# A change to a kernel

A Trainium2 kernel in Tile. Each change is traced through the code before it is run; then its result is given, and at the end why.

## The inputs

From the reference program:

~~~python
D_MODEL = 1024
BATCH = 1
SEQ = 1024
DEPTH = 2
N_A_LAYERS = DEPTH // 2
N_B_LAYERS = DEPTH - N_A_LAYERS
SSM_GROUP = 16
SSM_GROUPS = D_MODEL // SSM_GROUP
SSM_STATE = 64
DT_MIN = 0.001
DT_MAX = 0.1
HEAD_DIM = 64
HEADS_PER_GROUP = D_MODEL // HEAD_DIM
DILATED_GROUPS = ((128, 1), (512, 4), (2048, 16))
N_DIL = len(DILATED_GROUPS)
BAND = DILATED_GROUPS[0][0] // DILATED_GROUPS[0][1]
MAX_DIL = max(d for _, d in DILATED_GROUPS)
ATT_WIDTH = N_DIL * HEADS_PER_GROUP * HEAD_DIM
MERGED_WIDTH = HEADS_PER_GROUP * HEAD_DIM
NEG_BIG = -1e30
REL_BUCKETS = 32
REL_MAX_DIST = 2048
D_FF = 2816
CONV_WIDTH = 3
DN_ALPHA = (2.0 * DEPTH) ** 0.25
DN_BETA = (8.0 * DEPTH) ** -0.25
LN_EPS = 1e-5
kernel_name = 'yoco_s5_dilated_attn_deepnorm_trunk'
~~~

The reference program's inputs, by name, type and shape:

~~~text
x: float32 [1, 1024, 1024]
s5_lam_re: float32 [1, 64, 64]
s5_lam_im: float32 [1, 64, 64]
s5_log_dt: float32 [1, 64]
s5_b_re: float32 [1, 64, 64, 16]
s5_b_im: float32 [1, 64, 64, 16]
s5_c_re: float32 [1, 64, 16, 64]
s5_c_im: float32 [1, 64, 16, 64]
s5_d: float32 [1, 64, 16]
s5_w_glu: float32 [1, 1024, 1024]
s5_b_glu: float32 [1, 1024]
s5_w_out: float32 [1, 1024, 1024]
attn_w_kv: float32 [1024, 6144]
attn_w_q: float32 [1, 1024, 3072]
attn_w_out: float32 [1, 1024, 1024]
rel_bias: float32 [32, 48]
ffn_w_up: float32 [2, 1024, 5632]
ffn_conv_w: float32 [2, 3, 5632]
ffn_conv_b: float32 [2, 5632]
ffn_w_down: float32 [2, 2816, 1024]
ln_gain: float32 [2, 2, 1024]
ln_bias: float32 [2, 2, 1024]
~~~

## The kernel

This version passes the check below. Parts that the changes do not touch are left out, as marked.

~~~python
import math
from contextlib import ExitStack
import numpy as np
import concourse.bass as bass
import concourse.tile as tile
from concourse import mybir
from concourse.bass import ds, ts
F32 = mybir.dt.float32
F32R = mybir.dt.float32r
I32 = mybir.dt.int32
AF = mybir.ActivationFunctionType
ALU = mybir.AluOpType
# ... lines 13 to 15 left out
P = 128
D = 1024
T = 1024
# ... lines 19 to 23 left out
class Pool:
    def __init__(self, net, pool, bufs):
        self.net, self.pool, self.bufs = net, pool, bufs
    def tile(self, shape, dt, tag, name=None):
        bufs = self.bufs[tag] if tag in self.bufs else self.bufs["other"]
        return self.pool.tile(shape, dt, tag=tag, name=self.net.nm(name or tag), bufs=bufs)
class Net:
    def __init__(self, tc, ctx, a, out):
        self.tc, self.nc, self.a, self.out = tc, tc.nc, a, out
        self.ctx = ctx
        self.n = 0
    def pool(self, name, ctx=None, space=None, **bufs):
        kw = {} if space is None else {"space": space}
        p = (ctx or self.ctx).enter_context(self.tc.tile_pool(name=name, bufs=1, **kw))
        return Pool(self, p, bufs)
# ... lines 39 to 41 left out
    def persistent(self):
        nc, tc = self.nc, self.tc
        self.cp = self.pool("cp", other=1)
        self.ident = self.cp.tile([P, P], F32, "ident")
        self.lnT = self.cp.tile([P, 4, 2, KT], F32, "lnT")
        self.small = self.pool("small", other=3, fac=8)
# ... lines 48 to 50 left out
    def weight_pools(self, nw, nraw):
        self.rawp = self.pool("rawp", raw=nraw)
        self.wp = self.pool("wp", w=nw)
    def wload(self, src, pool=None, tag="w"):
        nc = self.nc
        pool = pool or self.wp
        raw = self.rawp.tile([P, D], F32, "raw", "raw")
        nc.sync.dma_start(raw[:], src)
        hi = pool.tile([P, D], F32R, tag, "wh")
        lo = pool.tile([P, D], F32R, tag, "wl")
        self.split(raw[:], hi[:], lo[:])
        return hi, lo
    def split(self, x, hi, lo, eng=None):
        nc = self.nc
        nc.scalar.copy(hi, x)
        (eng or nc.vector).tensor_tensor(out=lo, in0=x, in1=hi.bitcast(F32), op=ALU.subtract)
# ... lines 67 to 73 left out
    def type1(self, ps, w, xT, halves=(0, 1)):
# ... lines 75 to 81 left out
    def ln_stats(self, acc):
        nc, sp = self.nc, self.small
        st = sp.tile([P, 2, 6], F32, "st")
        for h in range(2):
            nc.vector.bn_stats(out=st[:, h, :], in_=acc[:, h * 512 : h * 512 + 512])
        mv = sp.tile([P, 2], F32, "mv")
        nc.vector.bn_aggr(out=mv[:], in_=st[:])
        v = sp.tile([P, 1], F32, "v")
        nc.vector.tensor_scalar(out=v[:], in0=mv[:, 1:2], scalar1=EPS, scalar2=None, op0=ALU.add)
        s = sp.tile([P, 1], F32, "s")
        nc.scalar.activation(s[:], v[:], AF.Sqrt)
        r = sp.tile([P, 1], F32, "r")
        nc.vector.reciprocal(r[:], s[:])
        t = sp.tile([P, 1], F32, "t")
        nc.vector.scalar_tensor_tensor(out=t[:], in0=r[:], scalar=r[:], in1=v[:], op0=ALU.mult, op1=ALU.mult)
        nc.vector.tensor_scalar(out=t[:], in0=t[:], scalar1=-0.5, scalar2=1.5, op0=ALU.mult, op1=ALU.add)
        r2 = sp.tile([P, 1], F32, "r2")
        nc.vector.tensor_tensor(out=r2[:], in0=r[:], in1=t[:], op=ALU.mult)
        return mv, r2
    def ln_apply(self, acc):
        mv, r = self.ln_stats(acc)
        self.nc.vector.tensor_scalar(
            out=acc[:], in0=acc[:], scalar1=mv[:, 0:1], scalar2=r[:], op0=ALU.subtract, op1=ALU.mult
        )
    def ln_affine(self, acc, gb, eng):
        eng.tensor_tensor(out=acc[:], in0=acc[:], in1=gb[0][:], op=ALU.mult)
        eng.tensor_tensor(out=acc[:], in0=acc[:], in1=gb[1][:], op=ALU.add)
    def ln_final(self, acc, gb, tt):
        nc = self.nc
        mv, r = self.ln_stats(acc)
        nc.vector.scalar_tensor_tensor(
            out=acc[:], in0=acc[:], scalar=mv[:, 0:1], in1=gb[0][:], op0=ALU.subtract, op1=ALU.mult
        )
        if tt < 6:
            nc.scalar.mul(acc[:], acc[:], r[:])
# ... lines 117 to 121 left out
    def load_gb(self, pool, i, tag="x"):
        r = []
        for j in range(2):
            t = pool.tile([P, D], F32, tag, "gb")
            self.nc.sync.dma_start(t[:], self.a["ln"][i, j : j + 1, :].broadcast_to([P, D]))
            r.append(t)
        return r
    def to_T(self, accs, hf, li, xp, tmp):
        nc = self.nc
        res = []
        for k in range(KT):
            ps = self.psp.tile([P, 512], F32, "tp")
# ... lines 134 to 136 left out
            if k % 2 == 0:
                two = tmp[0].tile([P, 2, 512], F32, tmp[1], "tmp")
# ... lines 139 to 147 left out
    def ffn(self, l, accs, hT, xp, wd_pool, first_half, after):
# ... lines 149 to 154 left out
        def start(ft, halves=(0, 1)):
            w = self.wload(a["w_up"][l, ft])
            ps = self.psp.tile([P, T], F32, "mm", "up")
            self.type1(ps, w, hT, halves)
            return w, ps
        def up(f):
# ... lines 161 to 182 left out
            hi = xp.tile([P, T], F32R, "x", "ah")
            lo = xp.tile([P, T], F32R, "x", "al")
            self.split(vf, hi[:], lo[:])
            return hi, lo
        def load_down(c, pool, tag):
            return [self.wload(a["w_down"][l, f], pool=pool, tag=tag) for f in c]
        def down(ws, aT, first, last):
            for tt in range(8):
                ps = self.psp.tile([P, D], F32, "mm", "dn")
                sl = slice(tt * P, tt * P + P)
                for i, (w, x) in enumerate(zip(ws, aT)):
                    ah, al = x[0][:, sl], x[1][:, sl]
                    for (l_, wi) in ((ah, 0), (ah, 1), (al, 0)):
                        for h in range(2):
                            nc.tensor.matmul(
                                ps[:, h * 512 : h * 512 + 512], l_, w[wi][:, h * 512 : h * 512 + 512],
                                start=(i == 0 and l_ is ah and wi == 0),
                                stop=(i == len(ws) - 1 and l_ is al),
# ... lines 201 to 214 left out
        for i in range(nch):
            c = list(range(i * CH, i * CH + CH))
            aT = [up(f) for f in c]
            if i == nch - 1:
                ws = load_down(prev[0], wd_pool, "wd") + load_down(c, self.xp, "x")
                down(ws, prev[1] + aT, first=False, last=True)
# ... lines 221 to 223 left out
NG = 3
LB = 384
def bias_onehot():
    oh = np.zeros((64, NG, LB), np.float32)
    for g, dil in enumerate((1, 4, 16)):
# ... lines 229 to 239 left out
def t5_bucket(dist):
# ... lines 241 to 243 left out
    dd = np.float32(max(dist, 1))
    large = exact + int(np.array(np.log(dd / exact) / math.log(2048 / exact) * (32 - exact)).astype(np.int64))
    return min(large, 31)
def attn_bias_rows(net, pool, ps1):
# ... lines 248 to 253 left out
    net.brow = net.dp.tile([NG, 16, LB], F32, name="brow")
    for g in range(NG):
        raw = pool.tile([P, 2, 512], F32, "s", "oh")
        nc.sync.dma_start(raw[0:64, 0, 0:LB], a["onehot"][:, g])
        ps = ps1.tile([P, 512], F32, "t", "bps")
        nc.tensor.matmul(ps[0:32, 0:LB], rb[:, g, :], raw[0:64, 0, 0:LB], start=True, stop=True)
        nc.scalar.copy(raw[0:16, 1, 0:LB], ps[0:16, 0:LB])
        nc.sync.dma_start(net.brow[g], raw[0:16, 1, 0:LB])
def attn_bias(net):
    net.bscr = []
    for g in range(NG):
        scr = net.dp.tile([16, P, LB], F32, name=f"bscr{g}")
        net.nc.gpsimd.dma_start(scr[:], net.brow[g].unsqueeze(1).broadcast_to([16, P, LB]))
        net.bscr.append(scr)
def skew(scr, h0, q0, qstep, nq):
    ap = scr[:]
    off = ap.offset + h0 * P * LB + q0 * (LB - 1) + 127
    return bass.AP(ap.tensor, off, [[qstep * (LB - 1), nq], [P * LB, 2], [1, 256]])
def tok_cols(xh, g, j):
    if g == 0:
        q = (j % 4) * P
        return slice(q, q + P)
    return slice(j // 2, 512, 4)
def tile_half(g, j):
    return j // 4 if g == 0 else j % 2
def value_tile(net, blk, j, hT, ws, ps, st):
    nc, g = net.nc, blk // 2
    hf = tile_half(g, j)
    for k in range(KT):
        x = hT[k][hf]
        cols = tok_cols(x, g, j)
        wh, wl = (w[:, (k % 2) * 512 : (k % 2) * 512 + 512] for w in ws[k // 2])
        net.mm3(ps, x[:, 0, cols], x[:, 1, cols], wh, wl, k == 0, k == KT - 1)
    (nc.scalar.copy if j % 2 else nc.vector.tensor_copy)(st.rearrange("p a b -> p (a b)"), ps)
    h0 = 4 * (blk % 2)
    nc.sync.dma_start(net.vscr[g, h0 : h0 + 4, :, j, :].rearrange("h p c -> p h c"), st)
def values_first(net, hT, pool):
    net.vscr = net.dp.tile([NG, 8, P, 8, P], F32, name="vscr")
    ws = [net.wload(net.a["w_v"][0, i], **({"pool": pool, "tag": "x"} if i == 3 else {})) for i in range(4)]
    for j in range(4):
        ps = net.psp.tile([P, T], F32, "mm", "v0")
        st = pool.tile([P, 8, P], F32, "x", "vs")
        value_tile(net, 0, j, hT, ws, ps[:, 0:512], st[:, 0:4])
    return ws[:3]
def attention(net, hT, ap, ws):
    nc = net.nc
    net.evn = 0
    for blk in range(2 * NG):
        if blk:
            ws = [net.wload(net.a["w_v"][blk, i], **({"pool": ap, "tag": "q"} if i < 3 else {})) for i in range(4)]
        else:
            ws = ws + [net.wload(net.a["w_v"][0, 3], pool=ap, tag="q")]
        for j in range(8) if blk else range(4, 8):
            ps = net.psA.tile([P, 512], F32, "mm", "v")
            st = ap.tile([P, 4, P], F32, "pt", "vs")
            value_tile(net, blk, j, hT, ws, ps[:], st[:])
    net.oscr = net.dp.tile([8, P, T], F32, name="oscr")
    nxt = Pair(net, 0, hT, ap)
    nxt.proj(0)
    for hp in range(8):
        pair = nxt
        for g in range(NG):
            if g:
                pair.proj(g)
            pair.scores(g)
        if hp < 7:
            nxt = Pair(net, hp + 1, hT, ap)
            nxt.proj(0)
        oT = pair.output()
    row = [[net.xp.tile([P, 2, 512], F32R, "x", "gT") for k in range(KT)] for _ in range(2)]
    for k in range(KT):
        if k < 7:
            raw = net.rawp.tile([P, T], F32, "raw", "oraw")
            nc.sync.dma_start(raw[:], net.oscr[k])
        else:
            raw = oT
        for hf in range(2):
            x = row[hf][k]
            net.split(raw[:, hf * 512 : hf * 512 + 512], x[:, 0, :], x[:, 1, :], nc.gpsimd if k < 7 else nc.vector)
    return [[row[hf][k] for hf in range(2)] for k in range(KT)]
def proj(net, w, hT, g, isq, ap):
    nc = net.nc
    wh = w[0][:].rearrange("p (k c) -> p k c", k=KT)
    wl = w[1][:].rearrange("p (k c) -> p k c", k=KT)
    X = [ap.tile([P, T], F32R, "q", "qs") for _ in range(2)]
    kl = None if isq else [ap.tile([P, T], F32R, "q", "kl") for _ in range(2)]
    for hf in range(2):
        sl = slice(hf * 512, hf * 512 + 512)
        ps = net.psA.tile([P, 512], F32, "mm", "qk")
# ... lines 343 to 369 stand in the diff
        nc = net.nc
        self.net, self.hp, self.hT, self.ap = net, hp, hT, ap
        self.qk = {}
        self.bt = ap.tile([P, NG, 2, 256], F32, "bt", "bt")
        for r in range(4):
            nc.sync.dma_start(self.bt[32 * r : 32 * r + 32, 0], skew(net.bscr[0], 2 * hp, r, 4, 32))
        for g in (1, 2):
            nc.sync.dma_start(self.bt[:, g], skew(net.bscr[g], 2 * hp, 0, 1, P))
    def proj(self, g):
        net, hp = self.net, self.hp
        self.qk[g] = [
# ... lines 381 to 387 stand in the diff
            self.st1 = sp.tile([P, 2, 2, 8], F32, "st1", "st1")
            self.st4 = sp.tile([P, 2, 2, 8], F32, "st4", "st4")
            self.mg = sp.tile([P, 2, 2, 8], F32, "mg", "mg")
        p1, p4, st1, mg = self.p1, self.p4, self.st1, self.mg
        q, k = self.qk[g]
        def ttr(out, s, b, m):
            nc.vector.tensor_tensor_reduce(
                out=out, in0=s, in1=b, scale=1.0, scalar=-3.0e38, op0=ALU.add, op1=ALU.max, accum_out=m
            )
        def smm(out, h, qs, ks):
            qx, kv = q[0][h], [k[0][h][:], k[1][h][:]]
            if isinstance(ks, int):
                kv = [x.rearrange("p (n r q) -> p n r q", n=2, r=4)[:, :, ks, :] for x in kv]
            else:
                kv = [x[:, ks] for x in kv]
            for i in range(2):
                nc.tensor.matmul(out, qx[:, qs], kv[i], start=(i == 0), stop=(i == 1))
        for h in range(2):
            if g == 0:
                for j in range(4):
                    ps = net.psS.tile([P, 512], F32, "s", "s")
                    for t in range(2):
                        n = 2 * j + t
                        lo = 128 if n == 0 else 0
                        o = ps[:, 256 * t + lo : 256 * t + 256]
                        smm(o, h, slice(n * P, n * P + P), slice((n - 1) * P + lo, n * P + P))
                    for t in range(2):
                        n = 2 * j + t
                        lo = 128 if n == 0 else 0
                        ttr(p1[h][:, n, lo:], ps[:, 256 * t + lo : 256 * t + 256], bt[:, 0, h, lo:], st1[:, h, 0, n : n + 1])
                nm = sp.tile([P, 8], F32, "nm1", "nm1")
                nc.vector.tensor_scalar(out=nm[:], in0=st1[:, h, 0], scalar1=-1.0, scalar2=None, op0=ALU.mult)
                for n in range(8):
                    x = p1[h][:, n, 128 if n == 0 else 0 :]
                    nc.scalar.activation(x, x, AF.Exp, bias=nm[:, n : n + 1], accum_out=st1[:, h, 1, n : n + 1])
            else:
                ps = net.psS.tile([P, 512], F32, "s", "s")
                for r in range(4):
                    sl = slice(r * P, r * P + P)
                    smm(ps[:, r * P : r * P + P], h, sl, sl)
                for r in range(4):
                    ttr(p4[h][:, r, (g - 1) * P : g * P], ps[:, r * P : r * P + P], bt[:, g, h, P:], mg[:, g - 1, h, 2 * r : 2 * r + 1])
                for j in range(2):
                    ps = net.psS.tile([P, 512], F32, "s", "s")
                    for t in range(2):
                        r = 2 * j + t
                        smm(ps[:, t * 256 : t * 256 + 256], h, slice(512 + r * P, 640 + r * P), r)
                    for t in range(2):
                        r = 2 * j + t
                        ttr(p4[h][:, r, g * 256 : g * 256 + 256], ps[:, t * 256 : t * 256 + 256], bt[:, g, h, :], mg[:, g - 1, h, 2 * r + 1 : 2 * r + 2])
# ... lines 438 to 444 stand in the diff
        for c, x in self.tiles4(h):
            nc.scalar.activation(x, x, AF.Exp, bias=nm[:, c : c + 1], accum_out=st4[:, 1, c : c + 1])
# ... lines 447 to 491 stand in the diff
        for g in range(NG):
# ... lines 493 to 506 stand in the diff
            for i, b in enumerate(blocks):
                nc.tensor.transpose(ps[:, i * P : i * P + P], b, net.ident[:])
            t = ap.tile([P, 512], F32, "pt", "pt")
            net.evn += 1
            (nc.scalar.copy if net.evn % 2 else nc.vector.tensor_copy)(t[:, :n], ps[:, :n])
            return t
        def pv(o, pieces):
            for v, oc, pt, st, sp_ in pieces:
                for h in range(2):
                    nc.tensor.matmul(
                        o[64 * h : 64 * h + 64, oc], v[:, 64 * h : 64 * h + 64], pt[h], start=st, stop=sp_
                    )
        o = net.psO.tile([P, T], F32, "o", "o")
        for b0, b1 in ((0, 2), (4, 6), (1, 3), (5, 7)):
            pt = []
            for h in range(2):
                bl = []
                for b in (b0, b1):
                    bl.append(p1[h][:, b, 128:256])
                    if b < 7:
                        bl.append(p1[h][:, b + 1, 0:128])
                pt.append(transposed(bl))
            for i, b in enumerate((b0, b1)):
                v = V[0][:, b, :]
                c = i * 256
                st, last = b in (0, 4), b in (3, 7)
                if b == 3:
                    pieces = [(v, slice(384, 512), [t[:, c : c + P] for t in pt], False, True),
                              (v, slice(512, 640), [t[:, c + P : c + 256] for t in pt], False, False)]
                else:
                    w = 128 if b == 7 else 256
                    pieces = [(v, slice(b * P, b * P + w), [t[:, c : c + w] for t in pt], st, last)]
                pv(o, pieces)
        oT = ap.tile([P, T], F32, "oT", "oT")
        nc.scalar.copy(
            oT[:].rearrange("p (n i r) -> p n r i", n=8, r=4), o[:].rearrange("p (n r i) -> p n r i", n=8, r=4)
        )
        o = net.psO.tile([P, T], F32, "o", "o")
        for j in range(2):
            for r in (2 * j, 2 * j + 1):
                pt = [transposed([p4[h][:, r, 0:128], p4[h][:, r, 256:384], p4[h][:, r, 128:256], p4[h][:, r, 512:640]]) for h in range(2)]
                for g in (1, 2):
                    pv(o, [(V[g][:, 2 * r, :], slice(r * 256, r * 256 + 256), [t[:, (g - 1) * 256 : g * 256] for t in pt],
                            g == 1 and r == 2 * j, False)])
            pt = [transposed([p4[h][:, r, g * 256 + 128 : g * 256 + 256] for r in (2 * j, 2 * j + 1) for g in (1, 2)]) for h in range(2)]
            for i, r in enumerate((2 * j, 2 * j + 1)):
                for g in (1, 2):
                    c = (2 * i + g - 1) * P
                    pv(o, [(V[g][:, 2 * r + 1, :], slice(r * 256 + 128, r * 256 + 256), [t[:, c : c + P] for t in pt],
                            False, i == 1 and g == 2)])
        nc.vector.tensor_tensor(
            out=oT[:].rearrange("p (n q r) -> p n q r", n=2, r=4),
            in0=oT[:].rearrange("p (n q r) -> p n q r", n=2, r=4),
            in1=o[:].rearrange("p (r n q) -> p n q r", r=4, n=2),
            op=ALU.add,
        )
        if self.hp < 7:
            nc.sync.dma_start(net.oscr[self.hp], oT[:])
        return oT
def setup(net, ctx):
    net.psA = net.pool("psA", ctx, PSUM, mm=2)
# ... lines 568 to 574 stand in the diff
CS = (4.166664568298827e-2, -1.388731625493765e-3, 2.443315711809948e-5)
def half_pi_parts():
    r, parts = math.pi / 2, []
    for _ in range(3):
        e = math.floor(math.log2(r)) - 7
        p = math.floor(r / 2.0**e) * 2.0**e
        parts.append(p)
        r -= p
    return parts + [r]
class S5:
    def __init__(self, net, sp, cs, psv, ps1):
        self.net, self.nc = net, net.nc
        self.sp, self.cs, self.psv, self.ps1 = sp, cs, psv, ps1
    def t(self, name="c", dt=F32):
        return self.cs.tile([P, 32], dt, "c32", name)
    def ts(self, x, s1, op0, s2=None, op1=None, e=None):
        o = self.t()
        (e or self.nc.vector).tensor_scalar(
            out=o[:], in0=x[:], scalar1=s1, scalar2=s2, op0=op0, **({"op1": op1} if op1 else {})
        )
        return o
    def tt(self, x, y, op, e=None):
        o = self.t()
        (e or self.nc.vector).tensor_tensor(out=o[:], in0=x[:], in1=y[:], op=op)
        return o
    def fma(self, x, s, y, e=None):
        if e is self.nc.gpsimd:
            return self.tt(self.ts(x, s, ALU.mult, e=e), y, ALU.add, e)
        o = self.t()
        self.nc.vector.scalar_tensor_tensor(out=o[:], in0=x[:], scalar=s, in1=y[:], op0=ALU.mult, op1=ALU.add)
        return o
    def rnd(self, x, s, b=0.0, e=None):
        if b:
            x, s = self.ts(x, s, ALU.mult, b, ALU.add, e), 1.0
        return self.ts(self.ts(x, s, ALU.mult, MAGIC, ALU.add, e), MAGIC, ALU.subtract, e=e)
# ... lines 610 to 620 left out
    def together(*gens):
        res, left = [None] * len(gens), list(enumerate(gens))
# ... lines 623 to 630 left out
    def g_exp(self, x):
        x = self.ts(x, -170.0, ALU.max, 170.0, ALU.min); yield
        k = self.ts(x, 1.0 / math.log(2.0), ALU.mult, MAGIC, ALU.add); yield
        k = self.ts(k, MAGIC, ALU.subtract); yield
# ... lines 635 to 637 left out
        k1 = self.ts(k1, MAGIC, ALU.subtract); yield
        p = self.ts(r, 1.0 / 5040, ALU.mult); yield
        k2 = self.tt(k, k1, ALU.subtract); yield
# ... lines 641 to 652 left out
    def g_sincos(self, th):
        q = self.ts(th, 2.0 / math.pi, ALU.mult, MAGIC, ALU.add); yield
        q = self.ts(q, MAGIC, ALU.subtract); yield
# ... lines 656 to 660 left out
        m = self.ts(m, MAGIC, ALU.subtract); yield
# ... lines 662 to 680 left out
        cn = self.tt(c1, s2, ALU.subtract); yield
        return self.tt(s1, c2, ALU.add), cn
    def g_den(self, lr, li):
# ... lines 684 to 687 left out
        self.nc.vector.reciprocal(rd[:], a[:])
        return rd
    def g_coeff(self, sn, cn, mag, lr, li, rd):
        m, a, sb = ALU.mult, ALU.add, ALU.subtract
# ... lines 692 to 696 left out
        x1 = self.tt(nr, lr, m); yield
        x4 = self.tt(nr, li, m); yield
        cr = self.tt(x1, x2, a); yield
        ci = self.tt(x3, x4, sb); yield
# ... lines 701 to 707 left out
    def load_params(self):
# ... lines 709 to 713 left out
        raw = self.s("braw")
        self.bb = [raw[:, i].rearrange("p (m c) -> p m c", c=16) for i in range(2)]
        self.cc = [cs.tile([P, 32, 16], F32, f"c{n}") for n in "ri"]
        for i, n in enumerate(("re", "im")):
# ... lines 718 to 721 left out
        self.eye = cs.tile([P, 16], F32, "eye")
        nc.sync.dma_start(self.eye[:], a["eye16"])
    def params(self):
        net, nc, cs = self.net, self.nc, self.cs
# ... lines 726 to 728 left out
        nc.scalar.mul(self.neg[:], net.ident[:], -1.0)
# ... lines 730 to 739 left out
        nc.gpsimd.tensor_tensor(
            out=self.de[:], in0=self.eye[:].unsqueeze(1).broadcast_to([P, 8, 16]),
            in1=self.dd[:].unsqueeze(2).broadcast_to([P, 8, 16]), op=ALU.mult,
# ... lines 743 to 749 left out
        self.tmp[e2] = [rt[:, i] for i in range(2)]
        x = cs.tile([P, 2, 32], F32, "rot0")
        nc.scalar.copy(x[:, 0], cn[:])
        nc.scalar.mul(x[:, 1], sn[:], -1.0)
# ... lines 754 to 759 left out
        for i, x in enumerate((cn, sn)):
# ... lines 761 to 763 left out
        nc.scalar.mul(self.npi[:], self.pw[:, 1], -1.0)
        self.raw, self.bb = self.bb, [cs.tile([P, 32, 16], F32, f"nb{n}") for n in "ri"]
        self.inputs(0, 8)
    def inputs(self, m0, m1):
        e, ms, sh = self.nc.vector, slice(m0, m1), [P, m1 - m0, 16]
        t = [x[:, : 16 * sh[1]].rearrange("p (m c) -> p m c", c=16) for x in self.big[0]]
        raw, nb = [x[:, ms] for x in self.raw], [x[:, ms] for x in self.bb]
        cb = [c[:, ms].unsqueeze(2).broadcast_to(sh) for c in self.co]
        e.tensor_tensor(out=t[0], in0=raw[0], in1=cb[0], op=ALU.mult)
        e.tensor_tensor(out=t[1], in0=raw[1], in1=cb[1], op=ALU.mult)
        e.tensor_tensor(out=nb[0], in0=t[0], in1=t[1], op=ALU.subtract)
        e.tensor_tensor(out=t[0], in0=raw[0], in1=cb[1], op=ALU.mult)
        e.tensor_tensor(out=t[1], in0=raw[1], in1=cb[0], op=ALU.mult)
        e.scalar_tensor_tensor(out=nb[1], in0=t[0], scalar=-1.0, in1=t[1], op0=ALU.mult, op1=ALU.subtract)
    def small_temps(self, shape, e):
        n = math.prod(shape)
        v = [x[:, : 2 * n].rearrange("p (a n) -> p a n", a=2) for x in self.tmp[e]]
        return [x.rearrange("p a (m k) -> p a m k", k=shape[-1]) for x in v] if len(shape) > 1 else v
    def powers(self, w, top, e):
        self.together(self.g_powers(w, top, e))
    def g_powers(self, w, top, e):
        n = 1
        while n <= top:
            t = self.small_temps((32, n), e)
            y = [w[:, i, :, n : n + 1].broadcast_to([P, 32, n]) for i in range(2)]
# ... lines 789 to 800 left out
    def g_cmul(self, o, x, y, t, eng, conj=False):
        e = eng.tensor_tensor
        sh = [P, 2] + list(x.shape[2:])
        yr, yi = ((y[:, 0], y[:, 1]) if not isinstance(y, list) else y)
        e(out=t[0], in0=x, in1=yr.unsqueeze(1).broadcast_to(sh), op=ALU.mult); yield
        e(out=t[1], in0=x, in1=yi.unsqueeze(1).broadcast_to(sh), op=ALU.mult); yield
        e(out=o[:, 0], in0=t[0][:, 0], in1=t[1][:, 1], op=ALU.add if conj else ALU.subtract); yield
        e(out=o[:, 1], in0=t[0][:, 1], in1=t[1][:, 0], op=ALU.subtract if conj else ALU.add); yield
    def g_cmulp(self, o, x, y, t, eng):
        e = eng.tensor_tensor
        e(out=t[0], in0=x[0], in1=y[0], op=ALU.mult); yield
        e(out=t[1], in0=x[1], in1=y[1], op=ALU.mult); yield
        e(out=o[0], in0=t[0], in1=t[1], op=ALU.subtract); yield
# ... lines 814 to 816 left out
    def s(self, name):
        return self.sp.tile([P, 2, 512], F32, "s", name)
# ... lines 819 to 821 left out
    def st_load(self, j):
        U = self.sp.tile([P, 1024], F32, "u", "U")
        self.nc.sync.dma_start(U[:], self.net.a["u"][:, j * 1024 : j * 1024 + 1024])
        self.S[j]["U"] = U
    def st_c0(self, j):
        S, ps_ = self.S[j], slice(4 * j, 4 * j + 4)
        S["W3"] = [self.sp.tile([P, 4, 9, 16], F32, "w3") for _ in range(2)]
        bz = self.bz[j % 2]
        for i in range(2):
            self.nc.scalar.copy(S["W3"][i][:, :, 0], self.cc[i][:, ps_, :])
            for g in range(2):
                s = slice(64 * g, 64 * g + 64)
                self.nc.scalar.copy(bz[s, i, :, g, :], self.bb[i][s, 4 * j : 4 * j + 4, :])
    def st_w3(self, j, eng):
        ps_ = slice(4 * j, 4 * j + 4)
        pk = [self.pw[:, i, ps_, 1:].unsqueeze(3).broadcast_to([P, 4, 8, 16]) for i in range(2)]
        ck = [w[:, ps_, :].unsqueeze(2).broadcast_to([P, 4, 8, 16]) for w in self.cc]
        t3 = self.big[0 if eng is self.nc.vector else 1]
        t3 = [t[:, :512].rearrange("p (m k c) -> p m k c", m=4, k=8) for t in t3]
        self.cmulp([w[:, :, 1:] for w in self.S[j]["W3"]], ck, pk, t3, eng)
    def st_ra(self, j, eng):
        S, ps_ = self.S[j], slice(4 * j, 4 * j + 4)
        S["R"] = R = self.s("R")
        rb = [self.rb[:, i, ps_, 0:8].unsqueeze(2).broadcast_to([P, 4, 8, 8]) for i in range(2)]
        ra = [self.ra[:, i, ps_, 0:8].unsqueeze(3).broadcast_to([P, 4, 8, 8]) for i in range(2)]
        t = self.big[0 if eng is self.nc.vector else 1]
        t = [x[:, :256].rearrange("p (m a b) -> p m a b", m=4, a=8) for x in t]
        o = [x[:, :, 0:8] for x in self.planes(R, "p (m a b) -> p m a b", m=4, a=16)]
        self.cmulp(o, rb, ra, t, eng)
    def st_rq(self, j):
        S = self.S[j]
        S["q"] = q = self.sp.tile([P, 2, 2, 4, 64], F32, "rq")
        r = S["R"][:].rearrange("p i (m a c) -> p i m a c", m=4, a=2)
        for m in range(4):
            for i in range(2):
                self.nc.scalar.mul(q[:, i, :, m], r[:, :, m, 0], self.ra[:, i, 4 * j + m, 8:9])
    def st_rb(self, j, eng):
        S, q = self.S[j], self.S[j]["q"]
        r = S["R"][:].rearrange("p i (m a c) -> p i m a c", m=4, a=2)
        eng.tensor_tensor(out=r[:, 0, :, 1], in0=q[:, 0, 0], in1=q[:, 1, 1], op=ALU.subtract)
        eng.tensor_tensor(out=r[:, 1, :, 1], in0=q[:, 0, 1], in1=q[:, 1, 0], op=ALU.add)
    def st_r8(self, j):
        nc, ps_ = self.nc, slice(4 * j, 4 * j + 4)
        r8 = self.sp.tile([P, 512], F32, "r8")
        r8v = r8[:].rearrange("p (m c) -> p m c", m=4)
        nc.gpsimd.memset(r8v[:, :, 0:1], 0.0)
        nc.scalar.copy(r8v[:, :, 1:], self.r8[:, ps_].unsqueeze(2).broadcast_to([P, 4, P - 1]))
        self.S[j]["r8"] = r8
    def st_wt(self, j):
        net, nc, ps_, S = self.net, self.nc, slice(4 * j, 4 * j + 4), self.S[j]
        pat, kw = "p (m s c) -> p m s c", dict(m=4, s=8)
        pk = [w.unsqueeze(3).broadcast_to([P, 4, 8, 16]) for w in (self.pw[:, 0, ps_, 0:8], self.npi[:, ps_, 0:8])]
        bk = [w[:, ps_, :].unsqueeze(2).broadcast_to([P, 4, 8, 16]) for w in self.bb]
# ... lines 875 to 881 left out
    def st_w1(self, j):
        net, nc, S = self.net, self.nc, self.S[j]
        x = S["wt"]
        W1 = self.s("W1")
        for i in range(2):
# ... lines 887 to 893 left out
            nc.scalar.copy(W1[:, i], ps[:])
        S["W1"] = W1
    def st_w2(self, j):
        nc, S = self.nc, self.S[j]
        ps = self.ps1.tile([P, 512], F32, "t", "mr")
# ... lines 899 to 905 left out
        ms = self.sp.tile([P, P], F32, "ms")
        nc.scalar.copy(ms[:], ps[:, 0:P])
        S["ms"] = ms
    def st_ms(self, j):
# ... lines 910 to 914 left out
        W2 = self.sp.tile([P, 8, P], F32, "w2")
# ... lines 916 to 920 left out
    def st_v(self, j):
        S = self.S[j]
        ps = self.psv.tile([P, 2, 512], F32, "v")
# ... lines 924 to 930 left out
    def st_scan(self, j):
        nc, S = self.nc, self.S[j]
        G, R = self.s("G"), S["R"]
        t = [x[:].rearrange("p (a n) -> p a n", a=2) for x in self.big[0]]
        self.cmul(G[:], S["v"][:], R[:], t, nc.vector, conj=True)
# ... lines 936 to 940 left out
        w = [x[:, :, 0:511] for x in (G[:], R[:], t[0], t[1])]
# ... lines 942 to 944 left out
    def st_y(self, j):
        nc, S = self.nc, self.S[j]
        Y = self.sp.tile([P, 1024], F32, "Y")
        ps = self.psv.tile([P, 2, 512], F32, "v", "y")
        for q in range(4):
# ... lines 950 to 954 left out
            for i in range(2):
                for h in range(2):
                    r = slice(64 * h, 64 * h + 64)
# ... lines 958 to 968 left out
    def st_t(self, j):
        net, nc, S = self.net, self.nc, self.S[j]
        S["o"] = [self.xp.tile([P, 2, 512], F32R, "x", "yT") for _ in range(2)]
        S["p"] = []
        for b in range(2):
# ... lines 974 to 978 left out
            for hf in range(2):
                hi, _, src = self.halves(S, b, hf)
                nc.scalar.copy(hi, src)
    def halves(self, S, b, hf):
        src = S["p"][b][:].rearrange("p (t c) -> p c t", t=4)[:, 64 * hf : 64 * hf + 64, :]
        x = S["o"][hf]
        hi, lo = (x[:, i, :].rearrange("p (c t) -> p c t", t=8)[:, :, 4 * b : 4 * b + 4] for i in range(2))
        return hi, lo, src
    def st_lo(self, j):
        S = self.S[j]
        for b in range(2):
            for hf in range(2):
                hi, lo, src = self.halves(S, b, hf)
                self.nc.vector.tensor_tensor(out=lo, in0=src, in1=hi.bitcast(F32), op=ALU.subtract)
    def run(self, xp, hT):
# ... lines 994 to 996 left out
        self.big = [[self.sp.tile([P, n], F32, f"tmp{e}{i}") for i in range(2)] for e, n in enumerate((1024, 512))]
        self.tmp = {nc.vector: [self.sp.tile([P, 1024], F32, "Y", "tmp2")[:] for _ in range(2)]}
# ... lines 999 to 1004 left out
    def emit(self):
        nc, pool = self.nc, self.nc.gpsimd
        zero = self.sp.tile([P, 8, P], F32, "w2", "zero")
# ... lines 1008 to 1059 left out
def glu(net, yT, pool, gp):
# ... lines 1061 to 1064 left out
    for f in range(KT):
        w = net.wload(a["w_glu"][f])
        ps = net.psp.tile([P, T], F32, "mm", "z")
# ... lines 1068 to 1072 left out
        for hf in range(2):
            sl = slice(hf * 512, hf * 512 + 512)
            y = yT[f][hf]
            nc.vector.tensor_tensor(out=t[:, sl], in0=y[:, 0, :].bitcast(F32), in1=y[:, 1, :].bitcast(F32), op=ALU.add)
            nc.vector.tensor_tensor(out=t[:, sl], in0=t[:, sl], in1=s[:, sl], op=ALU.mult)
            g = gp.tile([P, 2, 512], F32R, "y", "gT")
            net.split(t[:, sl], g[:, 0, :], g[:, 1, :])
# ... lines 1080 to 1082 left out
def out_proj(net, w, gT, load, accp, middle):
    nc = net.nc
    accs = []
    for tts in ((0, 1, 2), (3, 4, 5), (6, 7)):
# ... lines 1087 to 1089 left out
        pss = [net.psp.tile([P, D], F32, "mm", "wo") for _ in tts]
        for k in range(KT):
            wh, wl = net.wload(w[k])
            for tt, ps in zip(tts, pss):
                g, q = gT[k][tt // 4], tt % 4
                lh, ll = (g[:, i, q * P : q * P + P] for i in range(2))
                for h in range(2):
                    sl = slice(h * 512, h * 512 + 512)
                    net.mm3(ps[:, sl], lh, ll, wh[:, sl], wl[:, sl], k == 0, k == KT - 1)
        for tt, ps in zip(tts, pss):
            nc.vector.scalar_tensor_tensor(
                out=accs[tt][:], in0=accs[tt][:], scalar=ALPHA, in1=ps[:], op0=ALU.mult, op1=ALU.add
            )
            net.ln_apply(accs[tt])
        if 3 in tts:
            middle(accs)
    return accs
def program(tc, a, out):
    nc = tc.nc
    with ExitStack() as ctx:
        net = Net(tc, ctx, a, out)
        net.persistent()
        net.dp = ctx.enter_context(tc.tile_pool(name="dp", bufs=1, space=DRAM))
        xp = net.xp = net.pool("xp", x=16)
        yT = [[None, None] for _ in range(KT)]
        with ExitStack() as c:
            cs = net.pool("s5c", c, c32=31, other=1)
            sp = net.pool("s5", c, s=11, w3=8, w2=3, u=3, Y=2, ms=2, r8=2, rq=1, other=1)
            psv, ps1 = net.pool("psv", c, PSUM, v=2), net.pool("ps1", c, PSUM, t=4)
            s5 = S5(net, sp, cs, psv, ps1)
# ... lines 1120 to 1126 stand in the diff
                with ExitStack() as c:
                    gT = attention(net, hT, setup(net, c), V0)
            with ExitStack() as c:
                net.psp = net.pool(f"ps{l}", c, PSUM, mm=3, tp=2)
                accp = net.pool(f"acc{l}", c, acc=8)
                hT = [[None, None] for _ in range(KT)]
                def transposed(hf, li, tmp):
                    for k, t in enumerate(net.to_T(accs, hf, li, xp, tmp)):
                        hT[k][hf] = t
                with ExitStack() as c2:
                    gp = net.pool(f"g{l}", c2, y=16, sig=2)
                    def middle(accs):
                        for k, t in enumerate(net.to_T(accs, 0, 2 * l, xp, (gp, "sig"))):
                            hT[k][0] = t
                    if l == 0:
                        gT = glu(net, yT, gp, gp)
                        attn_bias(net)
                        def load(acc, tt):
                            nc.sync.dma_start(acc[:], a["x"][tt * P : tt * P + P, :])
                    else:
                        gb = net.load_gb(gp, 1, "y")
                        def load(acc, tt):
                            nc.sync.dma_start(acc[:], h1[tt * P : tt * P + P, :])
                            net.ln_affine(acc, gb, nc.gpsimd)
                    accs = out_proj(net, a["w_out0" if l == 0 else "w_out1"], gT, load, accp, middle)
                with ExitStack() as c2:
                    fp = net.pool(f"f{l}", c2, x=14, wd=4)
                    def first_half():
                        if True:
                            transposed(1, 2 * l, (fp, "x"))
# ... lines 1157 to 1175 left out
def feature_tiles(w):
    k, n = w.shape
    return w.reshape(k // P, P, n // P, P).transpose(2, 1, 0, 3).reshape(n // P, P, k)
def layout(i):
    g = lambda n: np.asarray(i[n])
    o = {}
    x = g("x")[0]
    o["x"] = x
    o["u"] = x.reshape(P, 8, 64, 16)[:, ::-1].transpose(1, 3, 2, 0).reshape(P, 64 * P)
    pl = lambda v: v.reshape(32, 2, 64).transpose(1, 2, 0).reshape(P, 32)
    o["lam_re"], o["lam_im"] = pl(g("s5_lam_re")[0]), pl(g("s5_lam_im")[0])
    o["log_dt"] = pl(np.broadcast_to(g("s5_log_dt")[0][:, None], (64, 64)))
    mat = lambda v: v.reshape(32, 2, 64, 16).transpose(1, 2, 0, 3).reshape(P, 32, 16)
    o["b_re"], o["b_im"] = mat(g("s5_b_re")[0]), mat(g("s5_b_im")[0])
    o["c_re"], o["c_im"] = (mat(g(n)[0].transpose(0, 2, 1)) for n in ("s5_c_re", "s5_c_im"))
    o["d_skip"] = g("s5_d")[0].reshape(8, P).T
    o["b_glu"] = g("s5_b_glu")[0].reshape(KT, P).T
    o["w_glu"] = feature_tiles(g("s5_w_glu")[0])
    o["w_out0"] = g("s5_w_out")[0].reshape(KT, P, D)
    o["w_out1"] = g("attn_w_out")[0].reshape(KT, P, D)
    kv = g("attn_w_kv")
    qk = lambda w: feature_tiles(w).reshape(NG, 8, P, D).transpose(1, 0, 2, 3)
    o["w_q"], o["w_k"] = qk(g("attn_w_q")[0]), qk(kv[:, : NG * D])
    o["w_v"] = kv[:, NG * D :].reshape(4, 2, P, 6, 512).transpose(3, 0, 2, 1, 4).reshape(6, 4, P, D)
    o["rel_bias"] = g("rel_bias")
    o["w_up"] = np.stack([feature_tiles(w) for w in g("ffn_w_up")])
    o["w_down"] = g("ffn_w_down").reshape(2, NF, P, D)
    cw = np.concatenate([g("ffn_conv_w"), g("ffn_conv_b")[:, None]], axis=1)
    o["convT"] = cw.reshape(2, 4, 2 * NF, P).transpose(0, 3, 1, 2)
    ln = np.stack([g("ln_gain").reshape(4, D), g("ln_bias").reshape(4, D)], axis=1)
    o["ln"] = ln
# ... lines 1207 to 1212 stand in the diff
    import concourse.bacc as bacc
    from concourse.bass_utils import run_bass_kernel_spmd
    arrays = layout(inputs)
    nc = bacc.Bacc("TRN2", target_bir_lowering=False, num_devices=1)
    a = {
        k: nc.dram_tensor(f"in_{k}", v.shape, mybir.dt.from_np(v.dtype), kind="ExternalInput").ap()
        for k, v in arrays.items()
    }
    out = nc.dram_tensor("out", (T, D), F32, kind="ExternalOutput").ap()
    with tile.TileContext(nc, schedule_with_timeline_sim=True) as tc:
        program(tc, a, out)
    r = run_bass_kernel_spmd(nc, [{f"in_{k}": v for k, v in arrays.items()}], core_ids=[0])
    return r.results[0]["out"].reshape(1, T, D)
~~~

## The check

Each version is built for the chip and then run in the instruction-level simulator with its race detector on. The run must end, and the outputs must be finite and agree with the reference within bounds. A version can fail by a data race, a semaphore race, a deadlock, NaN or inf, wrong values, a read of memory that it has not written, or a refusal by the build. The simulator fills memory that was never written with NaN and refuses most reads of bytes that still belong to an earlier tile. Tile gives a tile its slot at its first write; tiles of one tag take their slots in the order in which the code first writes them, while other ready work may be reordered; a deadlock over slots is found when the kernel is built.

## Change 1, to the kernel above

~~~diff
--- before.py
+++ after.py
@@ -343,27 +343,31 @@
         for k in range(KT):
             x = hT[k][hf]
             net.mm3(ps[:], wh[:, k, :], wl[:, k, :], x[:, 0, :], x[:, 1, :], k == 0, k == KT - 1)
-        tmp = ap.tile([P, 512], F32, "qt", "qt")
-        if g == 0:
-            o, i = tmp[:], ps[:]
-            if isq:
-                o = o.rearrange("p (n r i) -> p n r i", n=4, r=4)
-                i = i.rearrange("p (n i r) -> p n r i", n=4, r=4)
+        hi, lo = (ap.tile([P, 512], F32R, "qt", n) for n in ("qh", "ql"))
+        def view(t, src):
+            if g == 0 and not isq:
+                return t
+            if g == 0:
+                return t.rearrange("p (n i r) -> p n r i" if src else "p (n r i) -> p n r i", n=4, r=4)
+            return t.rearrange("p (q r) -> p r q" if src else "p (r q) -> p r q", r=4)
+        i, h_, l_ = view(ps[:], True), view(hi[:], False), view(lo[:], False)
+        if isq:
+            nc.scalar.copy(h_, i)
+            nc.vector.tensor_tensor(out=l_, in0=i, in1=h_.bitcast(F32), op=ALU.subtract)
         else:
-            o = tmp[:].rearrange("p (r q) -> p r q", r=4)
-            i = ps[:].rearrange("p (q r) -> p r q", r=4)
-        if isq:
-            nc.scalar.mul(o, i, 0.125)
-        else:
-            nc.scalar.copy(o, i)
+            nc.scalar.mul(h_, i, 0.125)
+            nc.vector.scalar_tensor_tensor(
+                out=l_, in0=i, scalar=0.125, in1=h_.bitcast(F32), op0=ALU.mult, op1=ALU.subtract
+            )
         for h in range(2):
-            r, o = slice(64 * h, 64 * h + 64), slice(64 - 64 * h, 128 - 64 * h)
-            hi = X[h][r, sl]
-            nc.scalar.copy(hi, tmp[r])
-            if not isq:
-                nc.scalar.copy(X[h][o, sl], tmp[r])
-            for lo in [X[h][o, sl]] if isq else [kl[h][r, sl], kl[h][o, sl]]:
-                nc.gpsimd.tensor_tensor(out=lo, in0=tmp[r], in1=hi.bitcast(F32), op=ALU.subtract)
+            r = slice(64 * h, 64 * h + 64)
+            for c in range(2):
+                o = slice(64 * c, 64 * c + 64)
+                if isq:
+                    nc.sync.dma_start(X[h][o, sl].bitcast(F32), (lo if c else hi)[r].bitcast(F32))
+                else:
+                    nc.sync.dma_start(X[h][o, sl].bitcast(F32), hi[r].bitcast(F32))
+                    nc.sync.dma_start(kl[h][o, sl].bitcast(F32), lo[r].bitcast(F32))
     return X, kl
 class Pair:
     def __init__(self, net, hp, hT, ap):
@@ -381,7 +385,7 @@
             proj(net, net.wload(net.a[w][hp, g]), self.hT, g, w == "w_q", self.ap) for w in ("w_q", "w_k")
         ]
     def scores(self, g):
-        net, nc, ap, sp, bt = self.net, self.net.nc, self.ap, self.net.small, self.bt
+        net, nc, ap, sp, bt = self.net, self.net.nc, self.ap, self.net.asp, self.bt
         if g == 0:
             self.p1 = [ap.tile([P, 8, 256], F32, "p1", "p1") for _ in range(2)]
             self.p4 = [ap.tile([P, 4, 768], F32, "p4", "p4") for _ in range(2)]
@@ -438,7 +442,7 @@
                 if g == 2 and self.hp == 7:
                     self.exps(h)
     def exps(self, h):
-        nc, sp, p4, st4 = self.net.nc, self.net.small, self.p4[h], self.st4[:, h]
+        nc, sp, p4, st4 = self.net.nc, self.net.asp, self.p4[h], self.st4[:, h]
         nm = sp.tile([P, 8], F32, "nm4", "nm4")
         nc.vector.tensor_tensor(out=st4[:, 0], in0=self.mg[:, 0, h], in1=self.mg[:, 1, h], op=ALU.max)
         nc.vector.tensor_scalar(out=nm[:], in0=st4[:, 0], scalar1=-1.0, scalar2=None, op0=ALU.mult)
@@ -447,45 +451,60 @@
     def tiles4(self, h):
         p4 = self.p4[h]
         return [(2 * r + n, p4[:, r, 256:768] if n else p4[:, r, 0:256]) for r in range(4) for n in range(2)]
-    def softmax(self, h):
-        nc, sp = self.net.nc, self.net.small
-        p1, st1, st4 = self.p1[h], self.st1[:, h], self.st4[:, h]
-        x1 = sp.tile([P, 2, 8], F32, "x1", "x1")
-        x4 = sp.tile([P, 2, 8], F32, "x4", "x4")
-        for aa in range(4):
-            for r in range(4):
-                A, R = slice(32 * aa, 32 * aa + 32), slice(32 * r, 32 * r + 32)
-                l1 = lambda t, s: t[s].rearrange("p s (n c) -> p s n c", c=4)[:, :, :, aa]
-                l4 = lambda t, s: t[s][:, :, 2 * r : 2 * r + 2]
-                nc.vector.tensor_copy(l4(x4, A), l1(st1, R))
-                nc.vector.tensor_copy(l1(x1, R), l4(st4, A))
-        f1, f4 = self.factor(st1, x1), self.factor(st4, x4)
-        for n in range(8):
-            x = p1[:, n, 128 if n == 0 else 0 :]
-            nc.vector.tensor_scalar(out=x, in0=x, scalar1=f1[:, n : n + 1], scalar2=None, op0=ALU.mult)
-        if self.hp < 7:
-            self.scale4(h, f4, nc.vector)
-        return f4
-    def scale4(self, h, f4, eng):
-        for c, x in self.tiles4(h):
-            eng.tensor_scalar(out=x, in0=x, scalar1=f4[:, c : c + 1], scalar2=None, op0=ALU.mult)
-    def factor(self, st, x):
-        nc = self.net.nc
-        f = lambda s: self.net.small.tile([P, 8], F32, "fac", s)
-        M = f("M")
-        nc.vector.tensor_tensor(out=M[:], in0=st[:, 0], in1=x[:, 0], op=ALU.max)
-        e, ex = f("e"), f("ex")
-        nc.vector.tensor_tensor(out=e[:], in0=st[:, 0], in1=M[:], op=ALU.subtract)
-        nc.vector.tensor_tensor(out=ex[:], in0=x[:, 0], in1=M[:], op=ALU.subtract)
+    def exchange(self, st, n, a, b):
+        net, nc = self.net, self.net.nc
+        bd = net.asp.tile([P, 4, 32], F32, "bd", "bd")
+        nc.vector.tensor_tensor(
+            out=bd[:, :, : 8 * n], in0=st.unsqueeze(1).broadcast_to([P, 4, 8 * n]),
+            in1=net.mask4[:].unsqueeze(2).broadcast_to([P, 4, 8 * n]), op=ALU.mult,
+        )
+        ps = net.psS.tile([P, 512], F32, "s", "x")
+        nc.tensor.matmul(
+            ps[:, : 32 * n], net.eye4[:], bd[:, :, : 8 * n], start=True, stop=True
+        )
+        return ps[:, : 32 * n].rearrange(f"p (c g {a} {b}) -> p g c {a} {b}", c=4, g=n, **({"r": 4} if a == "r" else {"a": 4}))
+    def softmax(self):
+        nc, sp = self.net.nc, self.net.asp
+        t = lambda shape, n: sp.tile([P] + shape, F32, n, n)
+        st1, st4 = self.st1, self.st4
+        x = t([2, 2, 8], "x1")
+        ps = self.exchange(st4[:].rearrange("p h s c -> p (h s c)"), 4, "r", "n")
+        for r in range(4):
+            R = slice(32 * r, 32 * r + 32)
+            nc.vector.tensor_copy(
+                x[R].rearrange("p h s (n a) -> p (h s) a n", a=4), ps[R, :, :, r, :]
+            )
+        M, e, y = t([2, 8], "M"), t([2, 2, 8], "e"), t([2, 2, 8], "y")
+        nc.vector.tensor_tensor(out=M[:], in0=st1[:, :, 0], in1=x[:, :, 0], op=ALU.max)
+        for i, s in enumerate((st1, x)):
+            nc.vector.tensor_tensor(out=e[:, i], in0=s[:, :, 0], in1=M[:], op=ALU.subtract)
         nc.scalar.activation(e[:], e[:], AF.Exp)
-        nc.scalar.activation(ex[:], ex[:], AF.Exp)
-        t = f("t")
-        nc.vector.tensor_tensor(out=t[:], in0=st[:, 1], in1=e[:], op=ALU.mult)
-        nc.vector.tensor_tensor(out=ex[:], in0=x[:, 1], in1=ex[:], op=ALU.mult)
-        nc.vector.tensor_tensor(out=t[:], in0=t[:], in1=ex[:], op=ALU.add)
-        nc.vector.reciprocal(t[:], t[:])
-        nc.vector.tensor_tensor(out=e[:], in0=e[:], in1=t[:], op=ALU.mult)
-        return e
+        for i, s in enumerate((st1, x)):
+            nc.vector.tensor_tensor(out=y[:, i], in0=s[:, :, 1], in1=e[:, i], op=ALU.mult)
+        nc.vector.tensor_tensor(out=M[:], in0=y[:, 0], in1=y[:, 1], op=ALU.add)
+        nc.vector.reciprocal(M[:], M[:])
+        f4 = t([2, 8], "f4")
+        g = t([2, 8], "g4")
+        nc.vector.tensor_tensor(out=g[:], in0=e[:, 1], in1=M[:], op=ALU.mult)
+        ps = self.exchange(g[:].rearrange("p h c -> p (h c)"), 2, "n", "a")
+        f1 = t([2, 8], "f1")
+        nc.vector.tensor_tensor(out=f1[:], in0=e[:, 0], in1=M[:], op=ALU.mult)
+        for a in range(4):
+            A = slice(32 * a, 32 * a + 32)
+            nc.vector.tensor_copy(
+                f4[A].rearrange("p h (r n) -> p h r n", r=4), ps[A, :, :, :, a]
+            )
+        for h in range(2):
+            for n in range(8):
+                p = self.p1[h][:, n, 128 if n == 0 else 0 :]
+                nc.vector.tensor_scalar(out=p, in0=p, scalar1=f1[:, h, n : n + 1], scalar2=None, op0=ALU.mult)
+        for c in range(8):
+            for h in range(2):
+                p = self.tiles4(h)[c][1]
+                if h:
+                    nc.scalar.mul(p, p, f4[:, h, c : c + 1])
+                else:
+                    nc.vector.tensor_scalar(out=p, in0=p, scalar1=f4[:, h, c : c + 1], scalar2=None, op0=ALU.mult)
     def output(self):
         net, nc, ap, p1, p4 = self.net, self.net.nc, self.ap, self.p1, self.p4
         V = []
@@ -493,14 +512,10 @@
             v = ap.tile([P, 8, P], F32, "V", "V")
             nc.sync.dma_start(v[:], net.vscr[g, self.hp])
             V.append(v)
-        for h in range(2):
-            if self.hp < 7:
+        if self.hp < 7:
+            for h in range(2):
                 self.exps(h)
-            f4 = self.softmax(h)
-            if self.hp == 7 and h == 0:
-                self.scale4(h, f4, nc.gpsimd)
-        if self.hp == 7:
-            self.scale4(1, f4, nc.vector)
+        self.softmax()
         def transposed(blocks):
             n = len(blocks) * P
             ps = net.psT.tile([P, 512], F32, "s", "t")
@@ -568,7 +583,12 @@
     net.psS = net.pool("psS", ctx, PSUM, s=4)
     net.psT = net.psS
     net.psO = net.pool("psO", ctx, PSUM, o=1)
-    return net.pool("ap", ctx, q=9, qt=2, V=2, oT=1, p1=2, p4=2, bt=1, pt=4)
+    net.asp = net.pool("asp", ctx, eye4=1, mask4=1, bd=1, x1=1, y=1, g4=1, other=2)
+    net.eye4 = net.asp.tile([P, P], F32, "eye4")
+    net.mask4 = net.asp.tile([P, 4], F32, "mask4")
+    net.nc.sync.dma_start(net.eye4[:], net.a["eye4"])
+    net.nc.sync.dma_start(net.mask4[:], net.a["mask4"])
+    return net.pool("ap", ctx, q=10, qt=4, V=2, oT=1, p1=2, p4=2, bt=1, pt=4)
 MAGIC = 12582912.0
 LN2_HI, LN2_LO = 0.693359375, -2.12194440e-4
 SN = (-1.6666654611e-1, 8.3321608736e-3, -1.9515295891e-4)
@@ -1120,7 +1140,7 @@
             s5.load_params()
             attn_bias_rows(net, sp, ps1)
             s5.run(xp, yT)
-        net.weight_pools(6, 2)
+        net.weight_pools(4, 2)
         h1 = net.dp.tile([T, D], F32, name="h1")
         for l in range(2):
             if l == 1:
@@ -1207,6 +1227,8 @@
     o["lnT"] = ln.reshape(4, 2, KT, P).transpose(3, 0, 1, 2)
     o["ident"] = np.eye(P, dtype=np.float32)
     o["eye16"] = np.tile(np.eye(16, dtype=np.float32), (8, 1))
+    o["eye4"] = np.tile(np.eye(32, dtype=np.float32), (4, 4))
+    o["mask4"] = np.repeat(np.eye(4, dtype=np.float32), 32, axis=0)
     o["onehot"] = bias_onehot()
     return {k: np.ascontiguousarray(v) for k, v in o.items()}
 def kernel(**inputs):
~~~

### Trace

1. The hunks, in order.
   - `proj`: `tmp` (tag "qt", F32) becomes `hi`, `lo` (tag "qt", F32R, [128,512]). The factor 0.125 moves from q to k. The partition copies into `X` and `kl` (tag "q") become `nc.sync.dma_start`.
   - `scores` and `exps`: small tiles come from `net.asp` instead of `net.small`.
   - `softmax`, `scale4` and `factor` are replaced by `exchange` (a matmul into a psS "s" tile, with `eye4` and `mask4`) and one `softmax` over both heads. Tags bd, x1, M, e, y, f4, g4, f1.
   - `output`: one `self.softmax()` call after the `exps`.
   - `setup`: new pool asp with two loaded constants. ap goes to q=10 (was 9) and qt=4 (was 2).
   - `program`: `net.weight_pools(6, 2)` becomes `net.weight_pools(4, 2)`, so tag "w" of `wp` has 4 slots.
   - `layout`: arrays `eye4` [128,128] and `mask4` [128,4].

2. `proj`, views. For g=0 and q, the source is "p (n i r) -> p n r i" and the destination "p (n r i) -> p n r i", as in the removed lines. For g=0 and k, the tile is unpermuted. For g=1,2, source "(q r)" and destination "(r q)" match the old `i` and `o`. Operand legality: `in0=i` is the only PSUM tensor and `in1` is SBUF. The Trainium skill allows VectorE at most one tensor input from PSUM, so this closes. Both engines work on `ps`, ScalarE first; the subtract reads `h_`, which the copy wrote, so a tracked dependency keeps their accesses to that bank apart.

3. `proj`, values. For q, c=0 puts `hi[r]` in rows 0:64 of `X[h]` and c=1 puts `lo[r]` in rows 64:128. For k, both halves of `X[h]` get hi and both halves of `kl[h]` get lo. `smm` contracts 128 rows twice: (qhi+qlo)·khi, then (qhi+qlo)·klo. Head 1 formerly had hi in rows 64:128, but k is equal in both halves, so the swap changes nothing. Scaling k by 0.125 instead of q gives the same product. The DMAs bitcast both sides to F32, so no cast is asked of the sync queue. Whether the builder wants F32R matmul operands written by a rounding instruction is not shown, and the Trainium skill does not say; the bits copied are already rounded ones.

4. Slots of "q" and "qt". One `proj(g)` call of a pair takes 2 tiles for q and 4 for k, 6 of 10. `scores(g)` follows before the next `proj`, so the first trip's tiles can be released while the next waits. The value weights take 3×2 = 6 of "q" for blk≥1. "qt" needs 2 per half, with 4 slots, released by their DMAs. No cycle here.

5. `exchange`. `eye4[k,m]` is 1 where k%32 == m%32, and `mask4[k,c]` is 1 where k//32 == c. The result is ps[m, c, x] = st[32c + m%32, x]. First call: n=4, 128 columns, string "(c g r n)" with c=4, g=4, r=4 and hence n=2. For r=1, `ps[R, :, :, 1, :]` has shape [32,4,4,2] and the destination "p (h s) a n" is [32,4,4,2], so x[32r+i, hs, 4n+a] = st4[32a+i, hs, 2r+n]. The removed `l1(x1, R)` from `l4(st4, A)` says the same. Second call: n=2, 64 columns, "(c g n a)", giving f4[32a+i, h, 2r+n] = g[32r+i, h, 4n+a], the inverse map. Both agree.

6. `softmax` arithmetic. M is the maximum, e the two exponentials, y the weighted sums, M is then reused as 1/(y0+y1). f1 = e0·M, and g = e1·M is sent back as f4. Could a scale run on un-exponentiated p4? `exps` stands before `self.softmax()` for hp<7, and inside `scores` for hp=7. That closes. `st1[:, h, 0, n]` is written for all n by `ttr`, and `st1[:, h, 1, n]` by `accum_out`, so nothing unwritten is read. `eye4` and `mask4` are loaded in `setup` and provided by `layout` under those names.

7. asp slots. st1, st4 and mg have 2 each, and the single-slot tags x1, y, bd, g4 have one live tile at a time: the second `bd` is written after the matmul of the first can be done, since g depends on it. Closed.

8. `weight_pools(4, 2)`. Question: who holds more than 4 tiles of tag "w" at once? `wload` takes two: `hi = pool.tile([P, D], F32R, tag, "wh")` and `lo`. In `values_first`, the list `for i in range(4)` sends only `i == 3` to `pool` with tag "x". So i=0,1,2 each take two from `wp`: 3 × 2 = 6 tiles, against 4 slots. The old constant 6 is exactly this count.

9. Can the third pair get a slot by an early release of the first? ws[0] fills slots 1,2 and ws[1] slots 3,4. ws[2] needs ws[0] or ws[1] released. `value_tile` reads `ws[k // 2]` for k=0..7 on every j. Trip j=0: k=0..3 run from ws[0], ws[1]; k=4 needs ws[2], not yet written. ws[0] is read again at j=1, 2 and 3. Could those reads be moved ahead of j=0's k=4? The tag "mm" of `net.psp` has 3 slots, so j=3's `ps` takes the slot of an earlier one. That slot is released only after its copy, which needs its k=7 and hence ws[2]. So j=3's reads of ws[0] and ws[1] cannot come first.

10. Further readers: `return ws[:3]` hands them to `attention`, whose blk=0 branch does `ws = ws + [net.wload(..., pool=ap, tag="q")]` and reads them for j=4..7. Releases depend on all accessors, so ws[0] is held still longer. The cycle is: ws[2]'s first write waits for ws[0]'s or ws[1]'s release; that release waits for j=3; j=3 waits for an earlier evacuation; that evacuation waits for ws[2].

11. Could `wp` be another pool at that time? The call of `values_first` lies in lines left out, but `attention(..., V0)` appends one weight to a list that must already hold three, which fits `ws[:3]`. The only printed call of `weight_pools` is the changed one, ahead of `for l in range(2)`. An unseen second call is not assumed.

12. Among the other users of "w", `out_proj` holds one weight per k, `glu` one per f, `proj` one per matrix, blk≥1 only i=3. These fit in 4. Space: `wp` gives back 2 × 4 KiB, while "q" and "qt" add 4 + 4 KiB and asp is small; the total cannot be formed from the printed lines.

13. Weighing: the projection, the exchange and the softmax close by their index maps. The certain fault is in the weight pool: six tiles of tag "w" live together over four slots, with no schedule that releases one. It should be met when the kernel is built, as a deadlock over slots.

Verdict before the run: it deadlocks (chance of passing: 4 in 100).

### Result

The version deadlocked.

~~~text
DeadlockException: Deadlock detected!
Tile wh_1055_7491 (needed by I-7493, InstTensorCopy from kernel.py::65) is waiting for a slot of tag 'w' of pool 'wp' (bufs=4); all of that tag's slots are held by wh_1049_7479, wh_1052_7485, wl_1050_7480, wl_1053_7486.
Tile v0_1066_7585 (needed by I-7587, InstMatmult from kernel.py::69) is waiting for a slot of tag 'mm' of pool 'ps0' (bufs=3); all of that tag's slots are held by v0_1060_7501, v0_1062_7529, v0_1064_7557.
Tile raw_1101_7829 (needed by I-7830, InstDMACopy from kernel.py::58) is waiting for a slot of tag 'raw' of pool 'rawp' (bufs=2); all of that tag's slots are held by raw_1054_7489, raw_1090_7711.
Tile tp_1073_7632 (needed by I-7633, InstMatmult from kernel.py::135) is waiting for a slot of tag 'tp' of pool 'ps0' (bufs=2); all of that tag's slots are held by tp_1068_7613, tp_1071_7623.
If the tiles on a line above must be live at the same time, raise bufs= for their tag or give some of them another tag.
  line 1244, in kernel: with tile.TileContext(nc, schedule_with_timeline_sim=True) as tc:
~~~

## Trying a fix

Steps 8 to 10 hold: `wh_1055_7491` is ws[2]'s first tile; the four holders are ws[0] and ws[1]; the three `v0` tiles fill "mm". Tag "w" needs six slots again; "q" pays, since `q=10` would bring the printed pools to 210 KiB of 208 usable.

~~~diff
--- before.py
+++ after.py
@@ -589,5 +589,5 @@
     net.nc.sync.dma_start(net.eye4[:], net.a["eye4"])
     net.nc.sync.dma_start(net.mask4[:], net.a["mask4"])
-    return net.pool("ap", ctx, q=10, qt=4, V=2, oT=1, p1=2, p4=2, bt=1, pt=4)
+    return net.pool("ap", ctx, q=8, qt=4, V=2, oT=1, p1=2, p4=2, bt=1, pt=4)
 MAGIC = 12582912.0
 LN2_HI, LN2_LO = 0.693359375, -2.12194440e-4
@@ -1141,5 +1141,5 @@
             attn_bias_rows(net, sp, ps1)
             s5.run(xp, yT)
-        net.weight_pools(4, 2)
+        net.weight_pools(6, 2)
         h1 = net.dp.tile([T, D], F32, name="h1")
         for l in range(2):
~~~

Six slots hold all three weight pairs, so `v0` can finish and release the rest. With `q=8`, `xp`, `rawp`, `wp` and `ap` total 64+8+24+106 = 202 KiB, as in the failing version; asp adds about 3 KiB. Tag "q" needs at most six live tiles, in the value blocks and in `proj`. The left-out persistent tiles make space uncertain, and the F32R tiles filled by DMA may be refused, a fault not reached so far. Passing is more likely than not. Chance of passing: 77 in 100.

The patched version passed the check.

The run confirms that six slots of "w" end the deadlock, that the space fits with `q=8`, and that the build accepts these F32R tiles filled by DMA; the patched version was not run on a chip. The patch cures the fault. It gives up the smaller weight pool and two slots of "q", one fewer than before the change. `q=9, qt=2` would total the same 202 KiB. That `q=8` was needed was not tested alone.

## Why change 1 failed

The deciding rule is in the check's own terms and in the build's message: tiles of one tag that must be live at the same time need as many slots. A tile read on every trip of a loop stays live until the last of those reads, and here those reads cannot all be moved ahead of the third pair's write. Before the change, `net.weight_pools(6, 2)` gave each tile of the three weight pairs its own slot, with none to spare.

On a chip. The build stops while the instructions are being ordered, so no program exists and nothing reaches a chip.

The trace in hindsight. The verdict was right, and steps 8 to 10 decide it.

Step 11 rested on left-out lines, the call of `values_first` and any second `weight_pools`; the message's "pool 'wp' (bufs=4)" settles it. Step 3 left open whether these F32R operands written by DMA are accepted, and the pass settles that for the build and the simulator. Step 12 left the space total open. The patched version fits with `w` at 6 and `q` at 8, the same printed total as the failing version; whether 6 and 10 would have fitted was not run.

To carry over. When a change lowers a pool's slot count, count the tiles of that tag which a loop reads on every trip or which are returned to a later caller, two per `wload` here, and compare that with the new count.
